# Three Strassen-style row pairs in the down projection, with the O-projection schedule, the sum tiles and the scratch buffers rearranged to match

A Trainium2 kernel in Tile, reviewed for correctness before it was run.

## The reference

~~~python
import jax, jax.numpy as jnp
from jax import lax
import numpy as np
D_MODEL = 2048
BATCH = 1
SEQ = 256
DEPTH = 1
MEM_LEN = 256
CONV_DIM = D_MODEL // 2
CONV_KERNEL = 31
SCONV_DIM = D_MODEL // 2
SCONV_KERNEL = 3
XATTN_DIM = D_MODEL // 2
XATTN_HEADS = 4
XATTN_HEAD_DIM = XATTN_DIM // XATTN_HEADS
N_BRANCH = 3
D_FF = 4 * D_MODEL
EPS = 1e-6
IN_SIZES = (CONV_DIM, CONV_DIM, SCONV_DIM, SCONV_DIM, SCONV_DIM, XATTN_DIM, N_BRANCH * D_MODEL)
IN_DIM = int(sum(IN_SIZES))
IN_SPLITS = tuple(int(v) for v in np.cumsum(IN_SIZES)[:-1])
kernel_name = "hybrid_conformer_shortconv_memxattn_block"
def rms_norm(x, g):
    xf = x.astype(jnp.float32)
    y = xf * lax.rsqrt(jnp.mean(xf * xf, axis=-1, keepdims=True) + EPS)
    return (y * g.astype(jnp.float32)).astype(x.dtype)
def layer_norm(x, g, b):
    xf = x.astype(jnp.float32)
    mu = jnp.mean(xf, axis=-1, keepdims=True)
    var = jnp.mean(jnp.square(xf - mu), axis=-1, keepdims=True)
    y = (xf - mu) * lax.rsqrt(var + EPS)
    return (y * g.astype(jnp.float32) + b.astype(jnp.float32)).astype(x.dtype)
def causal_depthwise_conv(u, w):
    k, c = w.shape
    return lax.conv_general_dilated(
        u, w[:, None, :].astype(u.dtype),
        window_strides=(1,), padding=[(k - 1, 0)],
        dimension_numbers=("NWC", "WIO", "NWC"),
        feature_group_count=c)
def memory_cross_attention(q, mem_n, w_kv):
    b, s, _ = q.shape
    m = mem_n.shape[1]
    kv = mem_n @ w_kv
    k, v = jnp.split(kv, 2, axis=-1)
    qh = q.reshape(b, s, XATTN_HEADS, XATTN_HEAD_DIM)
    kh = k.reshape(b, m, XATTN_HEADS, XATTN_HEAD_DIM)
    vh = v.reshape(b, m, XATTN_HEADS, XATTN_HEAD_DIM)
    scale = XATTN_HEAD_DIM ** -0.5
    scores = jnp.einsum("bshd,bmhd->bhsm", qh, kh).astype(jnp.float32) * scale
    probs = jax.nn.softmax(scores, axis=-1).astype(v.dtype)
    o = jnp.einsum("bhsm,bmhd->bshd", probs, vh)
    return o.reshape(b, s, XATTN_DIM)
def hybrid_layer(x, mem, g_mix_pre, w_in, conv_a_w, conv_a_b, ln_a_g, ln_a_b, w_a_out,
                 conv_b_w, w_b_out, g_mem, w_kv, w_x_out, w_o, g_mix_post,
                 g_mlp_pre, w_up, w_down, g_mlp_post):
    b, s, d = x.shape
    h = rms_norm(x, g_mix_pre)
    proj = h @ w_in
    a_val, a_gate, sb, sc, sx, q, gates = jnp.split(proj, IN_SPLITS, axis=-1)
    a = a_val * jax.nn.sigmoid(a_gate)
    a = causal_depthwise_conv(a, conv_a_w) + conv_a_b
    a = jax.nn.silu(layer_norm(a, ln_a_g, ln_a_b))
    y_a = a @ w_a_out
    u = causal_depthwise_conv(sc * sx, conv_b_w)
    y_b = (sb * u) @ w_b_out
    mem_n = rms_norm(mem, g_mem)
    y_x = memory_cross_attention(q, mem_n, w_kv) @ w_x_out
    g = jax.nn.sigmoid(gates).reshape(b, s, N_BRANCH, d)
    merged = g[:, :, 0] * y_a + g[:, :, 1] * y_b + g[:, :, 2] * y_x
    x = x + rms_norm(merged @ w_o, g_mix_post)
    h = rms_norm(x, g_mlp_pre)
    f = jnp.square(jax.nn.relu(h @ w_up)) @ w_down
    x = x + rms_norm(f, g_mlp_post)
    return x
def setup_inputs(seed: int = 0) -> dict:
    key = jax.random.key(seed)
    ks = jax.random.split(key, 24)
    f32 = jnp.float32
    def nrm(k, shape, scale):
        return jax.random.normal(k, shape, f32) * scale
    def gain(k, shape):
        return 1.0 + 0.02 * jax.random.normal(k, shape, f32)
    L, D = DEPTH, D_MODEL
    return {
        "x": nrm(ks[0], (BATCH, SEQ, D), 1.0),
        "mem": nrm(ks[1], (BATCH, MEM_LEN, D), 1.0),
        "g_mix_pre": gain(ks[2], (L, D)),
        "w_in": nrm(ks[3], (L, D, IN_DIM), D ** -0.5),
        "conv_a_w": nrm(ks[4], (L, CONV_KERNEL, CONV_DIM), CONV_KERNEL ** -0.5),
        "conv_a_b": nrm(ks[5], (L, CONV_DIM), 0.02),
        "ln_a_g": gain(ks[6], (L, CONV_DIM)),
        "ln_a_b": nrm(ks[7], (L, CONV_DIM), 0.02),
        "w_a_out": nrm(ks[8], (L, CONV_DIM, D), CONV_DIM ** -0.5),
        "conv_b_w": nrm(ks[9], (L, SCONV_KERNEL, SCONV_DIM), SCONV_KERNEL ** -0.5),
        "w_b_out": nrm(ks[10], (L, SCONV_DIM, D), SCONV_DIM ** -0.5),
        "g_mem": gain(ks[11], (L, D)),
        "w_kv": nrm(ks[12], (L, D, 2 * XATTN_DIM), D ** -0.5),
        "w_x_out": nrm(ks[13], (L, XATTN_DIM, D), XATTN_DIM ** -0.5),
        "w_o": nrm(ks[14], (L, D, D), D ** -0.5),
        "g_mix_post": gain(ks[15], (L, D)),
        "g_mlp_pre": gain(ks[16], (L, D)),
        "w_up": nrm(ks[17], (L, D, D_FF), D ** -0.5),
        "w_down": nrm(ks[18], (L, D_FF, D), D_FF ** -0.5),
        "g_mlp_post": gain(ks[19], (L, D)),
    }
def reference(x, mem, g_mix_pre, w_in, conv_a_w, conv_a_b, ln_a_g, ln_a_b, w_a_out,
              conv_b_w, w_b_out, g_mem, w_kv, w_x_out, w_o, g_mix_post,
              g_mlp_pre, w_up, w_down, g_mlp_post):
    for l in range(DEPTH):
        x = hybrid_layer(x, mem, g_mix_pre[l], w_in[l], conv_a_w[l], conv_a_b[l],
                         ln_a_g[l], ln_a_b[l], w_a_out[l], conv_b_w[l], w_b_out[l],
                         g_mem[l], w_kv[l], w_x_out[l], w_o[l], g_mix_post[l],
                         g_mlp_pre[l], w_up[l], w_down[l], g_mlp_post[l])
    return x
_drawn_inputs = setup_inputs
def setup_inputs(seed=0):
    import zlib
    import numpy as np
    out = dict(_drawn_inputs(seed))
    spreads = {}
    factors = {'conv_a_b': 3.23,
     'ln_a_g': 28.102,
     'ln_a_b': 30.125,
     'g_mem': 8.0,
     'g_mix_post': 3.691,
     'g_mlp_pre': 13.712,
     'g_mlp_post': 18.513}
    for name, (base, spread) in spreads.items():
        noise = np.random.default_rng([zlib.crc32(name.encode()), seed]).standard_normal(out[name].shape)
        drawn = base * np.exp(spread * noise) if base else spread * noise
        out[name] = __import__('jax').numpy.asarray(drawn.astype(out[name].dtype))
    for name, factor in factors.items():
        out[name] = (out[name] * factor).astype(out[name].dtype)
    return out
~~~

## The kernel before

This version passed the check below.

~~~python
from contextlib import ExitStack
import concourse.bass as bass
import concourse.tile as tile
from concourse import mybir
from concourse.masks import make_identity
from concourse._compat import with_exitstack
F32 = mybir.dt.float32
F32R = mybir.dt.float32r
BF16 = mybir.dt.bfloat16
AF = mybir.ActivationFunctionType
ALU = mybir.AluOpType
AX = mybir.AxisListType
P = 128
D = 2048
T = 256
KD = D // P
CH = 1024
NH = 4
HD = 256
FF = 8192
EPS = 1e-6
KA = 31
KB = 3
NC5 = 512
QS = HD ** -0.5
C_AV, C_AG, C_SB, C_SC, C_SX, C_Q, C_G = 0, 1024, 2048, 3072, 4096, 5120, 6144
V_MIX, V_MEM, V_MLP = 0, 16, 32
V_CAB, V_LNG, V_LNB = 48, 56, 64
V_CBW = 72
V_CAW = 96
V_N = 96 + KA * 8
TAPS = 3
X_PAIRS = ((0, 8), (1, 9), (2, 10))
GATES = ((0, 3), (2, 3), (0, 3))
O_PAIRS = ((0, 4), (1, 5), (2, 6))
D_PAIRS = ((0, 4), (1, 5))
TQ = ((0, 0), (1, 0), (0, 1), (1, 1))
LOOK = 4
PRIO = 400
RAW = 6
@with_exitstack
def tile_hybrid_block(ctx, tc, x, head, xT, mem, memT, vecs, w_in, w_a_out, w_b_out, w_kv, w_x_out, w_o,
                      g_mix_post, w_up, w_down, g_mlp_post, out):
    nc = tc.nc
    const = ctx.enter_context(tc.tile_pool(name="const", bufs=1))
    wp = ctx.enter_context(tc.tile_pool(name="wp", bufs=2))
    big = ctx.enter_context(tc.tile_pool(name="big", bufs=13))
    sm = ctx.enter_context(tc.tile_pool(name="sm", bufs=2))
    dram = ctx.enter_context(tc.tile_pool(name="dram", bufs=1, space=bass.MemoryType.DRAM))
    ps = ctx.enter_context(tc.tile_pool(name="ps", bufs=8, space=bass.MemoryType.PSUM))
    uid = [0]
    def name(p):
        uid[0] += 1
        return f"{p}_{uid[0]}"
    def bank():
        return ps.tile([P, 512], F32, tag="bank", name=name("bank"))
    def t8(shape, dt=F32):
        return big.tile(shape, dt, tag="t8", name=name("t8"))
    def t1k(cols=T, bufs=6):
        return sm.tile([P, cols], F32, tag=f"t{cols}", name=name("s"), bufs=bufs)
    def tiny(cols, bufs=12):
        return sm.tile([P, cols], F32, tag=f"tiny{cols}", name=name("y"), bufs=bufs)
    def mm(o, a, b, start, stop):
        nc.tensor.matmul(o, a, b, start=start, stop=stop)
    units = []
    ready = []
    pace = [None]
    def plan(w, row0, col0, nk=KD, sizes=None, gain=None):
        k = 0
        got = []
        for s in sizes or [2] * (nk // 2):
            units.append((w, row0 + k * P, col0, s, None if gain is None else gain + k))
            got.append((len(units) - 1, k, s))
            k += s
        return got
    def plan_rows(w, row0, col0, nk, pairs=(), lead=2, hold=0):
        taken = [k for p in pairs for k in p]
        rows = [("row", k, None) for k in range(nk) if k not in taken]
        parts = [(4 * j + at, what, k, j) for j, (k0, k1) in enumerate(pairs)
                 for what, k, at in (("first", k0, 0), ("second", k1, 1), ("outer", k0, 4.5), ("inner", k0, 6.5))]
        parts = [p[1:] for p in sorted(parts)]
        order, among = rows[:lead], rows[lead:-1]
        for n, p in enumerate(parts):
            while n >= hold and among and (len(among) - 0.5) * (len(parts) - hold) >= (len(rows) - 1 - lead) * (len(parts) - n):
                order.append(among.pop(0))
            order.append(p)
        got = []
        for what, k, j in order + among + rows[-1:]:
            units.append((w, row0 + k * P, col0, (what, j), None))
            got.append((what, k, j, len(units) - 1))
        return got, pairs
    held = {}
    def row_tiles():
        return (wp.tile([P, 2, NC5], F32R, tag="wh", name=name("wh"), bufs=5),
                wp.tile([P, 2, NC5], F32R, tag="wl", name=name("wl"), bufs=5))
    def fetch_row(w, r0, c0, what, j):
        part = slice(0, 2)
        if what == "inner":
            raw = held.pop(("first", j))
            del held["second", j]
        else:
            raw = wp.tile([P, 2, NC5], F32, tag="raw", name=name("raw"), bufs=RAW)
        if what == "outer":
            a, b = held["first", j], held["second", j]
            nc.vector.tensor_tensor(raw[:, 0], a[:, 1], b[:, 0], ALU.add)
            nc.vector.tensor_tensor(raw[:, 1], raw[:, 0], b[:, 1], ALU.add)
        elif what != "inner":
            nc.sync.dma_start(raw, w[r0:r0 + P, c0:c0 + 2 * NC5].rearrange("p (c n) -> p c n", c=2))
            held[what, j] = raw
            if what == "first":
                part = slice(1, 2)
        h, l = row_tiles()
        nc.scalar.copy(h[:, part], raw[:, part])
        pace[0] = nc.vector.tensor_tensor(l[:, part], raw[:, part], h[:, part].bitcast(F32), ALU.subtract).ins
        if what == "first":
            nc.gpsimd.dma_start(raw[:, 1], raw[:, 0], accum_op=ALU.add)
        elif what == "second":
            nc.gpsimd.dma_start(held["first", j][:, 0], raw[:, 0], accum_op=ALU.add)
        ready.append([(h[:, q], l[:, q]) for q in range(2)])
    def fetch_next():
        w, r0, c0, s, gain = units[len(ready)]
        if isinstance(s, tuple):
            return fetch_row(w, r0, c0, *s)
        raw = wp.tile([P, s, NC5], F32, tag="raw", name=name("raw"), bufs=RAW)
        nc.sync.dma_start(raw, w[r0:r0 + s * P, c0:c0 + NC5].rearrange("(k p) n -> p k n", p=P))
        h = wp.tile([P, s, NC5], F32R, tag="wh", name=name("wh"), bufs=5)
        l = wp.tile([P, s, NC5], F32R, tag="wl", name=name("wl"), bufs=5)
        if gain is None:
            nc.scalar.copy(h, raw)
            pace[0] = nc.vector.tensor_tensor(l, raw, h.bitcast(F32), ALU.subtract).ins
        else:
            for j in range(s):
                g = vec[:, gain + j:gain + j + 1]
                nc.scalar.mul(h[:, j, :], raw[:, j, :], g)
                pace[0] = nc.vector.scalar_tensor_tensor(l[:, j, :], raw[:, j, :], g, h[:, j, :].bitcast(F32),
                                                         ALU.mult, ALU.subtract).ins
        parts = [(h[:, j, :], l[:, j, :]) for j in range(s)]
        ready.append(parts)
    def fetch(upto):
        with tc.high_priority(offset=PRIO):
            while len(ready) <= min(upto, len(units) - 1):
                fetch_next()
    taps = []
    steps = []
    def between(ntaps=TAPS):
        if steps:
            steps.pop(0)()
        with tc.issue_after(pace[0]):
            for _ in range(min(ntaps, len(taps))):
                taps.pop(0)()
    def soon():
        return tc.high_priority(offset=2 * PRIO)
    def drain():
        while steps:
            steps.pop(0)()
    def in_unit(u):
        fetch(u + LOOK)
        return ready[u]
    def mm_channels(acc, k0, nk, parts, act, low_first, ts=None):
        lo = 0 if ts is None else ts.start
        both = [b.rearrange("p (h t) -> p h t", h=2) for b in acc]
        both = both if ts is None else [b[:, :, ts] for b in both]
        acts = [act(k0 + j) if ts is None else act(k0 + j)[:, :, ts] for j in range(len(parts))]
        def high():
            for j, (wh, wl) in enumerate(parts):
                for c in range(4):
                    mm(both[c], wh[:, c * P:(c + 1) * P], acts[j], k0 + j == 0 and lo == 0, k0 + j == nk - 1)
        def low():
            for j, (wh, wl) in enumerate(parts):
                for c in range(4):
                    mm(both[c][:, 0], wl[:, c * P:(c + 1) * P], acts[j][:, 0], False, False)
        for part in (low, high) if low_first else (high, low):
            part()
    def channels_first(group, act, nk=KD, late=None):
        acc = [bank() for _ in range(4)]
        turn = {u: (len(group) - n) % 2 == 1 for n, (u, k0, s) in enumerate(group)}
        turn[group[0][0]] = False
        lists = [group]
        if late is not None:
            lag = len(late) // 2
            lists = [group[lag:]]
            for t in range(2):
                for u, k0, s in group[:lag]:
                    w = in_unit(u)
                    mm_channels(acc, k0, nk, w, act, turn[u], slice(t * P, (t + 1) * P))
                    late.pop(0)()
        for u, k0, s in lists[0]:
            w = in_unit(u)
            mm_channels(acc, k0, nk, w, act, turn[u])
            if (k0 + s) % 4 == 0:
                between()
        return acc
    def mm_tokens(b, t, k, nk, wh, wl, a, cs=slice(0, NC5)):
        ts = slice(t * P, (t + 1) * P)
        b = b[:, :cs.stop - cs.start]
        mm(b, a[:, 0, ts], wh[:, cs], k == 0, False)
        mm(b, a[:, 0, ts], wl[:, cs], False, False)
        mm(b, a[:, 1, ts], wh[:, cs], False, k == nk - 1)
    def tokens_first(group, act, nk=KD, late=None, fine=False):
        acc = [bank() for _ in range(3 if fine else 2)]
        parts = [[(acc[0], slice(0, NC5))], [(acc[1], slice(0, NC5))]]
        if fine:
            parts[1] = [(acc[1], slice(0, T)), (acc[2], slice(T, NC5))]
        def do(group, t, parts):
            for u, k0, s in group:
                w = in_unit(u)
                for j in range(s):
                    for b, cs in parts:
                        mm_tokens(b, t, k0 + j, nk, *w[j], act(k0 + j), cs)
        for unit in group if late is None else group[:-4]:
            u, k0, s = unit
            w = in_unit(u)
            for j in range(s):
                for t in range(2):
                    for b, cs in parts[t]:
                        mm_tokens(b, t, k0 + j, nk, *w[j], act(k0 + j), cs)
            if (k0 + s) % 4 == 0:
                between()
        if late is not None:
            for t in range(2):
                do(group[-4:-2], t, parts[t])
                late.pop(0)(acc)
                for part in parts[t]:
                    do(group[-2:], t, [part])
                    late.pop(0)(acc)
        return acc
    def block(rows, act, forms=None, gathered=None):
        todo = []
        rows, pairs = rows
        def tile_of(k, t):
            return lambda: [act(k)[:, i, t * P:(t + 1) * P] for i in range(2)]
        def form(j, i):
            return lambda: [f[:, j, i, :] for f in forms]
        for what, k, j, u in rows:
            if what == "row":
                todo += [(u, f"C{t + 1}{2 - q}", tile_of(k, t), q) for t, q in TQ]
            elif what == "first":
                todo.append((u, "P1", tile_of(k, 0), 1))
            elif what == "second":
                todo += [(u, "C11", tile_of(k, 0), 1), (u, "C12", form(j, 3), 0)]
            elif what == "outer":
                todo += [(u, "P6", form(j, 1), 0), (u, "C21", tile_of(pairs[j][1], 1), 1)]
            else:
                todo += [(u, "Q5", form(j, 0), 1), (u, "P7", form(j, 2), 0)]
        todo[:8] = sorted(todo[:8], key=lambda x: x[1])
        last = {x[1]: i for i, x in enumerate(todo)}
        end = max((i for c, i in last.items() if c[0] != "C"), default=None)
        acc = {}
        for i, (u, c, a, q) in enumerate(todo):
            wh, wl = in_unit(u)[q]
            ah, al = a()
            first = c not in acc
            if first:
                acc[c] = bank()
            mm(acc[c], ah, wh, first, False)
            mm(acc[c], ah, wl, False, False)
            mm(acc[c], al, wh, False, i == last[c])
            if i == end:
                with soon():
                    gathered(acc)
            if i % 8 == 7:
                between()
        return acc
    def t512():
        return sm.tile([P, NC5], F32, tag="u512", name=name("u"), bufs=3)
    def gather(acc, sums):
        p1, u2 = sums(0, 1), t512()
        nc.scalar.copy(p1, acc["P1"])
        nc.vector.tensor_tensor(u2, acc["P6"], p1, ALU.add)
        nc.vector.tensor_tensor(sums(1, 1), acc["P7"], u2, ALU.add)
        nc.vector.tensor_tensor(sums(0, 0), acc["Q5"], u2, ALU.subtract)
        nc.vector.tensor_tensor(sums(1, 0), acc["Q5"], sums(1, 1), ALU.subtract)
    def gather_add(acc, sums):
        p1, u3 = t512(), t512()
        nc.scalar.copy(p1, acc["P1"])
        nc.vector.tensor_tensor(sums(0, 1), acc["P1"], sums(0, 1), ALU.add)
        nc.vector.tensor_tensor(p1, acc["P6"], p1, ALU.add)
        nc.vector.tensor_tensor(u3, acc["P7"], p1, ALU.add)
        nc.vector.tensor_tensor(p1, acc["Q5"], p1, ALU.subtract)
        nc.vector.tensor_tensor(sums(1, 1), sums(1, 1), u3, ALU.add)
        nc.vector.tensor_tensor(u3, acc["Q5"], u3, ALU.subtract)
        nc.vector.tensor_tensor(sums(0, 0), sums(0, 0), p1, ALU.add)
        nc.vector.tensor_tensor(sums(1, 0), sums(1, 0), u3, ALU.add)
    def halves(b, dst):
        t = t1k()
        nc.scalar.copy(t, b[:, T:])
        nc.vector.tensor_tensor(dst, b[:, :T], t, ALU.add)
    def split(src, dst_h, dst_l):
        nc.scalar.copy(dst_h, src)
        nc.vector.tensor_tensor(dst_l, src, dst_h.bitcast(F32), ALU.subtract)
    def pair(tiles):
        return lambda k: tiles[k // 4][:, k % 4]
    g_gate, g_y, g_up, g_dn = {}, {}, {}, {}
    g_q = [plan(w_in, 0, C_Q + i * NC5, sizes=[1, 1] + [2] * 7 if i == 0 else None) for i in range(2)]
    g_k, g_v, g_ag, g_av = [None] * 2, [None] * 2, [None] * 2, [None] * 2
    def plan_conformer(i):
        g_ag[i] = plan(w_in, 0, C_AG + i * NC5)
        g_av[i] = plan(w_in, 0, C_AV + i * NC5)
    plan_conformer(0)
    plan_conformer(1)
    for i in range(2):
        g_k[i] = plan(w_kv, 0, i * NC5)
        g_v[i] = plan(w_kv, 0, CH + i * NC5)
    def lagged(b, w):
        for n in range(2):
            g_gate[b, n] = plan_rows(w_in, 0, C_G + b * D + n * 2 * NC5, KD, X_PAIRS[:GATES[b][n]])
            g_y[b, n] = plan_rows(w, 0, n * 2 * NC5, 8)
    g_sc, g_sx, g_sb = [], [], []
    lagged(2, w_x_out)
    for i in range(2):
        g_sc.append(plan(w_in, 0, C_SC + i * NC5))
        g_sx.append(plan(w_in, 0, C_SX + i * NC5))
        g_sb.append(plan(w_in, 0, C_SB + i * NC5))
    lagged(1, w_b_out)
    lagged(0, w_a_out)
    g_o = [plan_rows(w_o, 0, 0, KD, O_PAIRS, hold=5), None] + [plan(w_o, 0, n * NC5) for n in (2, 3)]
    for blk in range(4):
        for g in range(4):
            g_up[blk, g] = plan(w_up, 0, blk * D + g * NC5, gain=V_MLP)
        for n in range(2):
            if blk < 3 or n == 0:
                g_dn[blk, n] = plan_rows(w_down, blk * D, n * 2 * NC5, KD, D_PAIRS, lead=4)
    for n in (2, 3):
        g_dn[3, n] = plan(w_down, 3 * D, n * NC5)
    vec = const.tile([P, V_N], F32, name="vec")
    ones = const.tile([P, P], F32, name="ones")
    nc.vector.memset(ones, 1.0)
    warm = const.tile([P, 1], F32, name="warm")
    nc.scalar.activation(warm, ones[:, 0:1], AF.Square)
    raws = {}
    def load_T(src, goff, tiles, k0, n):
        if src is head:
            both = t8([P, 1 + T])
            nc.sync.dma_start(both, head)
            raw = both[:, 1:].rearrange("p (k t) -> p k t", k=1)
        else:
            raw = t8([P, n, T])
            nc.sync.dma_start(raw, src[k0 * P:(k0 + n) * P, :].rearrange("(k p) t -> p k t", p=P))
        raws.setdefault(goff, []).append(raw)
        if k0 % 4 == 0:
            tiles.append(t8([P, 4, 2, T], F32R))
        for j in range(n):
            k = k0 + j
            g = both[:, 0:1] if src is head else vec[:, goff + k:goff + k + 1]
            hl = tiles[k // 4][:, k % 4]
            nc.scalar.mul(hl[:, 0, :], raw[:, j, :], g)
            nc.vector.scalar_tensor_tensor(hl[:, 1, :], raw[:, j, :], g, hl[:, 0, :].bitcast(F32),
                                           ALU.mult, ALU.subtract)
    xt, mt = [], []
    load_T(head, V_MIX, xt, 0, 1)
    fetch_next()
    nc.sync.dma_start(vec[:, :V_CAB], vecs[:, :V_CAB])
    fetch_next()
    for k0, n, nf in ((1, 3, 1), (4, 4, 2), (8, 4, 2), (12, 4, 2)):
        load_T(xT, V_MIX, xt, k0, n)
        for _ in range(nf):
            fetch_next()
    xg, mg = pair(xt), pair(mt)
    nc.sync.dma_start(vec[:, V_CAB:], vecs[:, V_CAB:])
    ident = const.tile([P, P], F32, name="ident")
    make_identity(nc, ident)
    mhalf = const.tile([P, 2], F32, name="mhalf")
    nc.gpsimd.memset(mhalf, -0.5)
    mean = [None]
    def rsqrt_mean(ssq, n, cols=2):
        v = tiny(cols)
        mean[0] = nc.vector.tensor_scalar(v, ssq, 1.0 / n, EPS, ALU.mult, ALU.add).ins
        r = tiny(cols)
        nc.gpsimd.tensor_tensor(r, v, mhalf[:, :cols], ALU.pow)
        return r
    def over_partitions(r, dst):
        b = bank()
        for t in range(2):
            dg = t1k(P, bufs=2)
            nc.vector.tensor_scalar(dg, ident, r[:, t:t + 1], None, ALU.mult)
            mm(b[:, t * P:(t + 1) * P], ones, dg, t == 0, t == 1)
        nc.vector.tensor_copy(dst, b[:, :T])
    def square_sum(goff, j, acc):
        raw = raws[goff][j]
        nc.scalar.activation(raw, raw, AF.Square)
        d = t1k() if j else acc
        nc.vector.tensor_reduce(d, raw.rearrange("p k t -> p t k"), AX.X, ALU.add)
        if j:
            nc.vector.tensor_tensor(acc, acc, d, ALU.add)
    def token_rsqrt(acc, n):
        b = bank()
        for t in range(2):
            mm(b[:, t:t + 1], acc[:, t * P:(t + 1) * P], ones[:, 0:1], t == 0, t == 1)
        return rsqrt_mean(b[:, 0:2], n)
    qt, kt, vt, oT, r_of = [None] * 2, [None] * 2, [None] * 2, [None] * 2, {}
    rx_bc = const.tile([P, T], F32, name="rx_bc")
    rm_bc = const.tile([P, T], F32, name="rm_bc")
    qsc = const.tile([P, 2], F32, name="qsc")
    nqsc = const.tile([P, 2], F32, name="nqsc")
    def queries(i, banks):
        qt[i] = t8([P, 4, 2, T], F32R)
        for c, b in enumerate(banks):
            s = t1k()
            halves(b, s)
            split(s, qt[i][:, c, 0, :], qt[i][:, c, 1, :])
    def keys(i, banks):
        kt[i] = t8([P, 4, 2, T], F32R)
        for c, b in enumerate(banks):
            s = t1k()
            halves(b, s)
            s2 = t1k()
            nc.vector.tensor_tensor(s2, s, rm_bc, ALU.mult)
            split(s2, kt[i][:, c, 0, :], kt[i][:, c, 1, :])
    def values(i, banks):
        vt[i] = v = t8([P, 2, 2, NC5], F32R)
        rm = r_of["m"]
        for m_, b in enumerate(banks):
            nc.scalar.mul(v[:, m_, 0, :], b, rm[:, m_:m_ + 1])
            nc.vector.scalar_tensor_tensor(v[:, m_, 1, :], b, rm[:, m_:m_ + 1], v[:, m_, 0, :].bitcast(F32),
                                           ALU.mult, ALU.subtract)
    def stats_x():
        r_of["x"] = rx = token_rsqrt(rx_bc, D)
        nc.vector.tensor_scalar(qsc, rx, QS, None, ALU.mult)
        nc.vector.tensor_scalar(nqsc, rx, -QS, None, ALU.mult)
    def stats_m():
        r_of["m"] = token_rsqrt(rm_bc, D)
    def attention(i, hd):
        st = {}
        def scores():
            sc = bank()
            for t in range(2):
                ts = slice(t * P, (t + 1) * P)
                o = sc[:, t * T:(t + 1) * T]
                for c in range(2):
                    q, kk = qt[i][:, 2 * hd + c], kt[i][:, 2 * hd + c]
                    mm(o, q[:, 0, ts], kk[:, 0], t == 0 and c == 0, False)
                    mm(o, q[:, 0, ts], kk[:, 1], False, False)
                    mm(o, q[:, 1, ts], kk[:, 0], False, t == 1 and c == 1)
            mx = tiny(2)
            nc.vector.tensor_reduce(mx, sc.rearrange("p (t m) -> p t m", t=2), AX.X, ALU.max)
            nb = tiny(2)
            nc.vector.tensor_tensor(nb, mx, nqsc, ALU.mult)
            st["pr"] = pr = t1k(2 * T, bufs=2)
            z = tiny(2)
            for t in range(2):
                nc.scalar.activation(pr[:, t * T:(t + 1) * T], sc[:, t * T:(t + 1) * T], AF.Exp,
                                     bias=nb[:, t:t + 1], scale=qsc[:, t:t + 1], accum_out=z[:, t:t + 1])
            rz = tiny(2)
            nc.vector.reciprocal(rz, z)
            for t in range(2):
                nc.vector.tensor_scalar(pr[:, t * T:(t + 1) * T], pr[:, t * T:(t + 1) * T], rz[:, t:t + 1], None,
                                        ALU.mult)
        def turn():
            pT = bank()
            for t in range(2):
                for m_ in range(2):
                    nc.tensor.transpose(pT[:, m_ * T + t * P:m_ * T + (t + 1) * P],
                                        st["pr"][:, t * T + m_ * P:t * T + (m_ + 1) * P], ident)
            st["pt"] = pt = sm.tile([P, 2, 2, T], F32R, tag="pt", name=name("pt"), bufs=1)
            split(pT.rearrange("p (m t) -> p m t", m=2), pt[:, :, 0, :], pt[:, :, 1, :])
        def mix():
            pt, v = st["pt"], vt[i]
            if hd == 0:
                oT[i] = t8([P, 4, 2, T], F32R)
            banks = []
            for c in range(2):
                b = bank()
                cs = slice((2 * hd + c) * P, (2 * hd + c + 1) * P)
                mm(b, v[:, 0, 0, cs], pt[:, 0], True, False)
                mm(b[:, :T], v[:, 0, 1, cs], pt[:, 0, 0], False, False)
                mm(b[:, :T], v[:, 1, 1, cs], pt[:, 1, 0], False, False)
                mm(b, v[:, 1, 0, cs], pt[:, 1], False, True)
                banks.append(b)
            for c, b in enumerate(banks):
                s = t1k()
                halves(b, s)
                split(s, oT[i][:, 2 * hd + c, 0, :], oT[i][:, 2 * hd + c, 1, :])
        return scores, turn, mix
    a_pad = big.tile([P, 8, KA - 1 + T], F32, tag="apad", name="a_pad", bufs=1)
    nc.gpsimd.memset(a_pad[:, :, 0:KA - 1], 0.0)
    conv = t8([P, 8, T])
    def tap(c, k):
        w = vec[:, V_CAW + k * 8 + c:V_CAW + k * 8 + c + 1]
        src = a_pad[:, c, k:k + T]
        if k == 0:
            nc.vector.tensor_scalar(conv[:, c, :], src, w, vec[:, V_CAB + c:V_CAB + c + 1], ALU.mult, ALU.add)
        else:
            nc.vector.scalar_tensor_tensor(conv[:, c, :], src, w, conv[:, c, :], ALU.mult, ALU.add)
    def conformer_in(i):
        sg = t8([P, 4, T])
        for c, b in enumerate(channels_first(g_ag[i], xg)):
            s = t1k()
            halves(b, s)
            nc.vector.tensor_tensor(s, s, rx_bc, ALU.mult)
            nc.scalar.activation(s, s, AF.Sigmoid)
            nc.vector.tensor_tensor(sg[:, c, :], s, rx_bc, ALU.mult)
        for c, b in enumerate(channels_first(g_av[i], xg)):
            s = t1k()
            halves(b, s)
            nc.vector.tensor_tensor(a_pad[:, i * 4 + c, KA - 1:], s, sg[:, c, :], ALU.mult)
        taps.extend(lambda c=c, k=k: tap(c, k) for k in range(KA) for c in range(4 * i, 4 * i + 4))
    def mem_part(k):
        load_T(memT, V_MEM, mt, 4 * k, 4)
    def sq_x(*parts):
        for j in parts:
            square_sum(V_MIX, j, rx_bc)
    def sq_m(j):
        square_sum(V_MEM, j, rm_bc)
    queries(0, channels_first(g_q[0], xg))
    steps += [lambda: sq_x(0, 1), lambda: sq_x(2, 3), lambda: sq_x(4), stats_x, lambda: over_partitions(r_of["x"], rx_bc),
              lambda: mem_part(0), lambda: mem_part(1), lambda: mem_part(2), lambda: mem_part(3),
              lambda: sq_m(0), lambda: sq_m(1), lambda: sq_m(2), lambda: sq_m(3), stats_m,
              lambda: over_partitions(r_of["m"], rm_bc)]
    queries(1, channels_first(g_q[1], xg))
    conformer_in(0)
    conformer_in(1)
    drain()
    keys(0, channels_first(g_k[0], mg))
    values(0, tokens_first(g_v[0], mg))
    a0, a1 = attention(0, 0), attention(0, 1)
    steps += [lambda: None, a0[0], a1[0], a0[1], a0[2], a1[1], a1[2]]
    keys(1, channels_first(g_k[1], mg))
    values(1, tokens_first(g_v[1], mg))
    drain()
    a0, a1 = attention(1, 0), attention(1, 1)
    steps += [lambda: None, a0[0], a1[0], a0[1], a0[2], a1[1], a1[2]]
    m = [None, None]
    def quarter_sums(tiles, pairs, into):
        n = len(pairs)
        f = t8([P, n, 4, P])
        both = t8([P, 2, n, T])
        for i in range(2):
            k = pairs[0][i]
            hl = tiles[k // 4][:, k % 4:k % 4 + n]
            nc.vector.tensor_tensor(both[:, i], hl[:, :, 0, :].bitcast(F32), hl[:, :, 1, :].bitcast(F32), ALU.add)
        a11, a21, a12, a22 = (both[:, i, :, t * P:(t + 1) * P] for i in range(2) for t in range(2))
        nc.vector.tensor_tensor(f[:, :, 0, :], a21, a22, ALU.subtract)
        nc.vector.tensor_tensor(f[:, :, 1, :], f[:, :, 0, :], a11, ALU.subtract)
        nc.vector.tensor_tensor(f[:, :, 2, :], a11, a21, ALU.subtract)
        nc.vector.tensor_tensor(f[:, :, 3, :], a12, f[:, :, 1, :], ALU.add)
        fh, fl = t8([P, n, 4, P], F32R), t8([P, n, 4, P], F32R)
        split(f, fh, fl)
        into.extend([fh, fl])
    xf, of = [], []
    def gates(b, n):
        s = t8([P, 2, 2, NC5])
        acc = block(g_gate[b, n], xg, xf, lambda acc: gather(acc, lambda t, q: s[:, t, q, :]))
        with soon():
            for t, q in TQ:
                src = acc[f"C{t + 1}{2 - q}"]
                if GATES[b][n]:
                    nc.vector.tensor_tensor(s[:, t, q, :], src, s[:, t, q, :], ALU.add)
                    src = s[:, t, q, :]
                nc.scalar.activation(s[:, t, q, :], src, AF.Sigmoid, scale=r_of["x"][:, t:t + 1])
        return s
    def out_of(b, n, act, s):
        acc = block(g_y[b, n], act)
        if b == 2:
            m[n] = t8([P, 2, 2, NC5])
        for t, q in TQ:
            y, mn, sn = acc[f"C{t + 1}{2 - q}"], m[n][:, q, t, :], s[:, t, q, :]
            if b == 2:
                nc.vector.tensor_tensor(mn, y, sn, ALU.mult)
            else:
                nc.vector.tensor_tensor(sn, y, sn, ALU.mult)
                nc.vector.tensor_tensor(mn, mn, sn, ALU.add)
    def branch(b, act, behind=lambda n: None, amid=lambda n: None):
        for n in range(2):
            s = gates(b, n)
            if n == 0:
                drain()
            amid(n)
            out_of(b, n, act, s)
            behind(2 * n)
            behind(2 * n + 1)
    steps.append(lambda: quarter_sums(xt, X_PAIRS, xf))
    branch(2, pair(oT))
    uT = [None, None]
    for i in range(2):
        cx = t8([P, 4, KB - 1 + T])
        nc.gpsimd.memset(cx[:, :, 0:KB - 1], 0.0)
        for c, b in enumerate(channels_first(g_sc[i], xg)):
            s = t1k()
            halves(b, s)
            nc.vector.tensor_tensor(cx[:, c, KB - 1:], s, rx_bc, ALU.mult)
        for c, b in enumerate(channels_first(g_sx[i], xg)):
            s = t1k()
            halves(b, s)
            nc.vector.tensor_tensor(s, s, rx_bc, ALU.mult)
            nc.vector.tensor_tensor(cx[:, c, KB - 1:], cx[:, c, KB - 1:], s, ALU.mult)
        u = t8([P, 4, T])
        for c in range(4):
            for k in range(KB):
                w = vec[:, V_CBW + k * 8 + i * 4 + c:V_CBW + k * 8 + i * 4 + c + 1]
                if k == 0:
                    nc.vector.tensor_scalar(u[:, c, :], cx[:, c, 0:T], w, None, ALU.mult)
                else:
                    nc.vector.scalar_tensor_tensor(u[:, c, :], cx[:, c, k:k + T], w, u[:, c, :], ALU.mult, ALU.add)
            nc.vector.tensor_tensor(u[:, c, :], u[:, c, :], rx_bc, ALU.mult)
        banks = channels_first(g_sb[i], xg)
        uT[i] = t8([P, 4, 2, T], F32R)
        for c, b in enumerate(banks):
            s = t1k()
            halves(b, s)
            nc.vector.tensor_tensor(s, s, u[:, c, :], ALU.mult)
            split(s, uT[i][:, c, 0, :], uT[i][:, c, 1, :])
    aT = [None, None]
    ln = {}
    def every_channel(v):
        return v.rearrange("p (o t) -> p o t", o=1).broadcast_to([P, 8, T])
    def channel_sum(src):
        ln["s"] = s = t1k()
        nc.vector.tensor_reduce(s, src.rearrange("p c t -> p t c"), AX.X, ALU.add)
    def ln_mean():
        b = bank()
        mm(b[:, :T], ones, ln["s"], True, True)
        mu = t1k()
        nc.vector.tensor_scalar(mu, b[:, :T], 1.0 / CH, None, ALU.mult)
        nc.vector.tensor_tensor(conv, conv, every_channel(mu), ALU.subtract)
    def ln_square():
        sq = t8([P, 8, T])
        nc.scalar.activation(sq, conv, AF.Square)
        channel_sum(sq)
    def ln_var():
        ln["r"] = token_rsqrt(ln["s"], CH)
    def ln_scale():
        bc = t1k()
        over_partitions(ln["r"], bc)
        nc.vector.tensor_tensor(conv, conv, every_channel(bc), ALU.mult)
    def swish():
        sg = t8([P, 8, T])
        for c in range(8):
            g, bb = vec[:, V_LNG + c:V_LNG + c + 1], vec[:, V_LNB + c:V_LNB + c + 1]
            nc.scalar.activation(sg[:, c, :], conv[:, c, :], AF.Sigmoid, bias=bb, scale=g)
            nc.vector.tensor_scalar(conv[:, c, :], conv[:, c, :], g, bb, ALU.mult, ALU.add)
        nc.vector.tensor_tensor(conv, conv, sg, ALU.mult)
    def ln_out(i):
        aT[i] = t8([P, 4, 2, T], F32R)
        split(conv[:, i * 4:(i + 1) * 4, :], aT[i][:, :, 0, :], aT[i][:, :, 1, :])
    branch(1, pair(uT))
    while taps:
        taps.pop(0)()
    steps += [lambda: channel_sum(conv), ln_mean, ln_square, ln_var, ln_scale, swish, lambda: ln_out(0),
              lambda: ln_out(1)]
    merged = [None] * 4
    def turn_merged(n):
        mtile = t8([P, 4, 2, T], F32R)
        for j in range(2):
            b = bank()
            bv = b.rearrange("p (k t) -> p k t", k=2)
            for k in range(2):
                for t in range(2):
                    nc.tensor.transpose(bv[:, k, t * P:(t + 1) * P],
                                        m[n // 2][:, n % 2, t, (2 * j + k) * P:(2 * j + k + 1) * P], ident)
            split(bv, mtile[:, 2 * j:2 * j + 2, 0, :], mtile[:, 2 * j:2 * j + 2, 1, :])
        merged[n] = mtile
    def sums_for_o(n):
        if n == 1:
            steps.append(lambda: quarter_sums(merged, O_PAIRS, of))
    branch(0, lambda k: pair(aT)(k), behind=lambda n: steps.append(lambda: turn_merged(n)), amid=sums_for_o)
    xr, x2 = [], []
    gp = a_pad.rearrange("p c t -> p (c t)")[:, :D]
    nc.sync.dma_start(gp, g_mix_post.partition_broadcast(P))
    for t in range(2):
        xr.append(t8([P, D]))
        nc.sync.dma_start(xr[t], x[t * P:(t + 1) * P, :])
        x2.append(t8([P, D]))
    sso = [const.tile([P, 4], F32, name=f"sso{t}") for t in range(2)]
    ss2 = [const.tile([P, 4], F32, name=f"ss2{t}") for t in range(2)]
    ssf = [const.tile([P, 4 + t], F32, name=f"ssf{t}") for t in range(2)]
    def junk():
        return sm.tile([P, NC5], BF16, tag="junk", name=name("junk"), bufs=2)
    def after_o(n, t, b):
        ns = slice(n * NC5, (n + 1) * NC5)
        nc.scalar.activation(junk(), b, AF.Square, accum_out=sso[t][:, n:n + 1])
        nc.vector.tensor_tensor(x2[t][:, ns], b, gp[:, ns], ALU.mult)
    def row_rsqrt(ss):
        q = tiny(1)
        nc.vector.tensor_reduce(q, ss, AX.X, ALU.add)
        return rsqrt_mean(q, D, cols=1)
    h2 = [t8([P, 4, 2, T], F32R) for _ in range(4)]
    def residual(t):
        ro = row_rsqrt(sso[t])
        for n in range(4):
            ns = slice(n * NC5, (n + 1) * NC5)
            nc.vector.scalar_tensor_tensor(x2[t][:, ns], x2[t][:, ns], ro, xr[t][:, ns], ALU.mult, ALU.add)
    def turn_x2(t, n):
        b = bank()
        bv = b.rearrange("p (k t) -> p k t", k=4)
        ts = slice(t * P, (t + 1) * P)
        for k in range(4):
            kk = n * 4 + k
            nc.tensor.transpose(bv[:, k, :], x2[t][:, kk * P:(kk + 1) * P], ident)
        with soon():
            split(bv, h2[n][:, :, 0, ts], h2[n][:, :, 1, ts])
    def o_part(t, q):
        return x2[t][:, q * NC5:(q + 1) * NC5]
    acc = block(g_o[0], pair(merged), of, lambda acc: gather(acc, o_part))
    for t, q in TQ:
        nc.vector.tensor_tensor(o_part(t, q), acc[f"C{t + 1}{2 - q}"], o_part(t, q), ALU.add)
        after_o(q, t, o_part(t, q))
    for t, b in enumerate(tokens_first(g_o[2], pair(merged))):
        after_o(2, t, b)
    drain()
    def o_0a(acc):
        pass
    def o_0b(acc):
        with soon():
            after_o(3, 0, acc[0])
            residual(0)
    def o_1a(acc):
        turn_x2(0, 0)
        turn_x2(0, 1)
    def o_1b(acc):
        with soon():
            after_o(3, 1, acc[1])
            residual(1)
        turn_x2(0, 2)
        turn_x2(0, 3)
    tokens_first(g_o[3], pair(merged), late=[o_0a, o_0b, o_1a, o_1b])
    turns = [lambda n=n: turn_x2(1, n) for n in range(4)]
    r2 = tiny(2)
    r2_bc = rm_bc
    def stats_2():
        for t in range(2):
            for n in range(4):
                ns = slice(n * NC5, (n + 1) * NC5)
                nc.scalar.activation(junk(), x2[t][:, ns], AF.Square, accum_out=ss2[t][:, n:n + 1])
            q = tiny(1)
            nc.vector.tensor_reduce(q, ss2[t], AX.X, ALU.add)
            v = tiny(1)
            nc.vector.tensor_scalar(v, q, 1.0 / D, EPS, ALU.mult, ALU.add)
            nc.gpsimd.tensor_tensor(r2[:, t:t + 1], v, mhalf[:, :1], ALU.pow)
    gq = a_pad.rearrange("p c t -> p (c t)")[:, :D]
    def load_gq():
        nc.sync.dma_start(gq, g_mlp_post.partition_broadcast(P))
    x2_kept = [dram.tile([P, D], F32, tag=f"x2{t}", name=f"x2_kept{t}") for t in range(2)]
    def keep_x2():
        for t in range(2):
            nc.sync.dma_start(x2_kept[t], x2[t])
    late_rf = []
    acc2 = [t8([P, D]) for _ in range(2)]
    def after_down(blk, n, t, b, c0=0, c1=NC5):
        b = b[:, :c1 - c0]
        ns = slice(n * NC5 + c0, n * NC5 + c1)
        nc.vector.tensor_tensor(acc2[t][:, ns], b, acc2[t][:, ns], ALU.add)
        if blk == 3:
            j = n + (c0 > 0)
            nc.scalar.activation(junk()[:, c0:c1], acc2[t][:, ns], AF.Square, accum_out=ssf[t][:, j:j + 1])
            nc.vector.tensor_tensor(res[t][:, ns], acc2[t][:, ns], gq[:, ns], ALU.mult)
    def finish(t, rf, c0, c1):
        ns = slice(c0, c1)
        nc.vector.scalar_tensor_tensor(res[t][:, ns], res[t][:, ns], rf, x2[t][:, ns], ALU.mult, ALU.add)
        nc.sync.dma_start(out[t * P:(t + 1) * P, ns], res[t][:, ns])
    def down_sums(fd, j, qa, qb):
        s = t512().rearrange("p (i t) -> p i t", i=4)
        nc.vector.tensor_tensor(s[:, 0, :], qa[:, P:], qb[:, P:], ALU.subtract)
        nc.vector.tensor_tensor(s[:, 1, :], s[:, 0, :], qa[:, :P], ALU.subtract)
        nc.vector.tensor_tensor(s[:, 2, :], qa[:, :P], qa[:, P:], ALU.subtract)
        nc.vector.tensor_tensor(s[:, 3, :], qb[:, :P], s[:, 1, :], ALU.add)
        split(s, fd[:, 0, j], fd[:, 1, j])
    for blk in range(4):
        f, kept = [], []
        fd = t8([P, 2, len(D_PAIRS), 4, P], F32R)
        for g in range(4):
            first = blk == 0 and g == 0
            if first:
                steps += [stats_2, lambda: over_partitions(r2, r2_bc), keep_x2, load_gq]
            banks = channels_first(g_up[blk, g], pair(h2),
                                   late=turns if first else None)
            ft = t8([P, 4, 2, T], F32R)
            for c, b in enumerate(banks):
                s = t1k()
                halves(b, s)
                nc.vector.scalar_tensor_tensor(s, s, 0.0, r2_bc, ALU.max, ALU.mult)
                paired = c < len(D_PAIRS)
                q = (sm.tile([P, T], F32, tag="kept", name=name("q"), bufs=len(D_PAIRS)) if g == 0 and paired else t1k())
                nc.vector.tensor_tensor(q, s, s, ALU.mult)
                split(q, ft[:, c, 0, :], ft[:, c, 1, :])
                if g == 0 and paired:
                    kept.append(q)
                elif g == 1 and paired:
                    down_sums(fd, c, kept[c], q)
            f.append(ft)
        if blk == 3:
            res = [t8([P, D]) for _ in range(2)]
            for t in range(2):
                x2[t] = t8([P, D])
                nc.sync.dma_start(x2[t], x2_kept[t])
        forms = [fd[:, i] for i in range(2)]
        for n in range(2 if blk < 3 else 1):
            def part(t, q):
                return acc2[t][:, (2 * n + q) * NC5:(2 * n + q + 1) * NC5]
            acc = block(g_dn[blk, n], pair(f), forms,
                        lambda acc: gather(acc, part) if blk == 0 else gather_add(acc, part))
            for t, q in TQ:
                after_down(blk, 2 * n + q, t, acc[f"C{t + 1}{2 - q}"])
        for n in (2, 3) if blk == 3 else ():
            if n == 3:
                def none(acc):
                    pass
                def d_0(acc):
                    after_down(3, 3, 0, acc[0])
                    rf = row_rsqrt(ssf[0])
                    for n in range(3):
                        finish(0, rf, n * NC5, (n + 1) * NC5)
                    late_rf.append(rf)
                def d_1a(acc):
                    after_down(3, 3, 1, acc[1], 0, T)
                def d_1(acc):
                    after_down(3, 3, 1, acc[2], T, NC5)
                    rf = row_rsqrt(ssf[1])
                    with tc.issue_after(mean[0]):
                        finish(0, late_rf[0], 3 * NC5, D)
                    for c0, c1 in ((0, 256), (256, 768), (768, 1408), (1408, D)):
                        finish(1, rf, c0, c1)
                tokens_first(g_dn[blk, n], pair(f), late=[none, d_0, none, d_1a, d_1], fine=True)
            else:
                for t, b in enumerate(tokens_first(g_dn[blk, n], pair(f))):
                    after_down(blk, n, t, b)
def _layout(inputs):
    import numpy as np
    def arr(n):
        return np.asarray(inputs[n])
    def cols(v):
        return v.reshape(-1, P).T
    x, mem = arr("x")[0], arr("mem")[0]
    caw, cbw = arr("conv_a_w")[0], arr("conv_b_w")[0]
    vecs = np.concatenate(
        [cols(arr("g_mix_pre")[0]), cols(arr("g_mem")[0]), cols(arr("g_mlp_pre")[0]), cols(arr("conv_a_b")[0]),
         cols(arr("ln_a_g")[0]), cols(arr("ln_a_b")[0]), cols(cbw), cols(caw)], axis=1)
    head = np.concatenate([arr("g_mix_pre")[0][:P, None], x.T[:P]], axis=1)
    arrays = {"x": x, "head": head, "xT": x.T, "mem": mem, "memT": mem.T, "vecs": vecs}
    for n in ("w_in", "w_a_out", "w_b_out", "w_kv", "w_x_out", "w_o", "g_mix_post", "w_up", "w_down", "g_mlp_post"):
        arrays[n] = arr(n)[0]
    return {f"in_{n}": np.ascontiguousarray(a) for n, a in arrays.items()}
def kernel(**inputs):
    import concourse.bacc as bacc
    from concourse.bass_utils import run_bass_kernel_spmd
    arrays = _layout(inputs)
    nc = bacc.Bacc("TRN2", target_bir_lowering=False, num_devices=1)
    args = [nc.dram_tensor(n, a.shape, mybir.dt.from_np(a.dtype), kind="ExternalInput").ap()
            for n, a in arrays.items()]
    args.append(nc.dram_tensor("out_0", (T, D), F32, kind="ExternalOutput").ap())
    with tile.TileContext(nc) as tc:
        tile_hybrid_block(tc, *args)
    r = run_bass_kernel_spmd(nc, [arrays], core_ids=[0])
    return r.results[0]["out_0"].reshape(1, T, D)
~~~

## The change

The change extends the paired-row scheme, which replaces eight quarter products with seven, from two to three pairs in every down-projection block. The larger quarter sums no longer fit one 8 KiB tile, so the high and low parts get a `t8` tile each, and a `u512` buffer is dropped to pay for the extra `kept` row. In the O projection, the plain rows are held back until more pair parts have been issued. The last two transposes of the merged activations move one slot later to suit.

~~~diff
--- before.py
+++ after.py
@@ -32,9 +32,9 @@
 TAPS = 3
 X_PAIRS = ((0, 8), (1, 9), (2, 10))
 GATES = ((0, 3), (2, 3), (0, 3))
 O_PAIRS = ((0, 4), (1, 5), (2, 6))
-D_PAIRS = ((0, 4), (1, 5))
+D_PAIRS = ((0, 4), (1, 5), (2, 6))
 TQ = ((0, 0), (1, 0), (0, 1), (1, 1))
 LOOK = 4
 PRIO = 400
 RAW = 6
@@ -261,9 +261,9 @@
             if i % 8 == 7:
                 between()
         return acc
     def t512():
-        return sm.tile([P, NC5], F32, tag="u512", name=name("u"), bufs=3)
+        return sm.tile([P, NC5], F32, tag="u512", name=name("u"), bufs=2)
     def gather(acc, sums):
         p1, u2 = sums(0, 1), t512()
         nc.scalar.copy(p1, acc["P1"])
         nc.vector.tensor_tensor(u2, acc["P6"], p1, ALU.add)
@@ -312,9 +312,9 @@
         g_sx.append(plan(w_in, 0, C_SX + i * NC5))
         g_sb.append(plan(w_in, 0, C_SB + i * NC5))
     lagged(1, w_b_out)
     lagged(0, w_a_out)
-    g_o = [plan_rows(w_o, 0, 0, KD, O_PAIRS, hold=5), None] + [plan(w_o, 0, n * NC5) for n in (2, 3)]
+    g_o = [plan_rows(w_o, 0, 0, KD, O_PAIRS, hold=8), None] + [plan(w_o, 0, n * NC5) for n in (2, 3)]
     for blk in range(4):
         for g in range(4):
             g_up[blk, g] = plan(w_up, 0, blk * D + g * NC5, gain=V_MLP)
         for n in range(2):
@@ -689,8 +689,9 @@
         with soon():
             split(bv, h2[n][:, :, 0, ts], h2[n][:, :, 1, ts])
     def o_part(t, q):
         return x2[t][:, q * NC5:(q + 1) * NC5]
+    steps.insert(0, lambda: None)
     acc = block(g_o[0], pair(merged), of, lambda acc: gather(acc, o_part))
     for t, q in TQ:
         nc.vector.tensor_tensor(o_part(t, q), acc[f"C{t + 1}{2 - q}"], o_part(t, q), ALU.add)
         after_o(q, t, o_part(t, q))
@@ -752,12 +753,12 @@
         nc.vector.tensor_tensor(s[:, 0, :], qa[:, P:], qb[:, P:], ALU.subtract)
         nc.vector.tensor_tensor(s[:, 1, :], s[:, 0, :], qa[:, :P], ALU.subtract)
         nc.vector.tensor_tensor(s[:, 2, :], qa[:, :P], qa[:, P:], ALU.subtract)
         nc.vector.tensor_tensor(s[:, 3, :], qb[:, :P], s[:, 1, :], ALU.add)
-        split(s, fd[:, 0, j], fd[:, 1, j])
+        split(s, fd[0][:, j], fd[1][:, j])
     for blk in range(4):
         f, kept = [], []
-        fd = t8([P, 2, len(D_PAIRS), 4, P], F32R)
+        fd = [t8([P, len(D_PAIRS), 4, P], F32R) for _ in range(2)]
         for g in range(4):
             first = blk == 0 and g == 0
             if first:
                 steps += [stats_2, lambda: over_partitions(r2, r2_bc), keep_x2, load_gq]
@@ -781,13 +782,12 @@
             res = [t8([P, D]) for _ in range(2)]
             for t in range(2):
                 x2[t] = t8([P, D])
                 nc.sync.dma_start(x2[t], x2_kept[t])
-        forms = [fd[:, i] for i in range(2)]
         for n in range(2 if blk < 3 else 1):
             def part(t, q):
                 return acc2[t][:, (2 * n + q) * NC5:(2 * n + q + 1) * NC5]
-            acc = block(g_dn[blk, n], pair(f), forms,
+            acc = block(g_dn[blk, n], pair(f), fd,
                         lambda acc: gather(acc, part) if blk == 0 else gather_add(acc, part))
             for t, q in TQ:
                 after_down(blk, 2 * n + q, t, acc[f"C{t + 1}{2 - q}"])
         for n in (2, 3) if blk == 3 else ():
~~~

## The check

The check is the build for the chip, then a run in the instruction-level simulator with its race detector on. The run must end, and the outputs must be finite and agree with the reference within bounds. The ways it can end:

A. it passes
B. a data race: two accesses to the same memory (SBUF, PSUM or DRAM) that nothing orders, a PSUM bank conflict among them
C. a semaphore race: a wait that different increments can meet, or an increment or clear that is not ordered with a wait and can change what the wait sees
D. deadlock or hang: instructions wait on each other for ever, whether the build finds the cycle, the simulator stops, or the run times out
E. NaN or inf turns up in an output or on the way
F. wrong values: finite, but they differ from the reference by more than the check allows
G. a read of memory that was never written or still holds another tile's data, or an access out of bounds
H. the build refuses the kernel: no space, an operand or instruction that the hardware rules do not allow, or a check of the builder such as low-precision accumulation
I. the chip stops the program with an error

## The review, before the run

**Down-projection indices and values.** `D_PAIRS` now holds (2,6). `paired = c < len(D_PAIRS)` keeps c = 0..2 from g = 0 and combines them with the same c from g = 1, which are rows c and 4+c. The four sums in `down_sums` match those in `quarter_sums`. `fd[0][:, j]` has shape [P,4,P], and `block` indexes `f[:, j, i, :]` correctly. Safe.

**SBUF space.** Each `fd` tile is 3·4·128·4 = 6144 B and fits an 8 KiB slot. `kept` grows by 1 KiB and `u512` shrinks by 2 KiB, so the net is smaller. Safe.

**`u512` with two buffers.** `gather_add` needs two, while `gather` and `down_sums` need one each. None is held across another. Safe.

**`t8` slots in the MLP.** `h2` 4, `acc2` 2, `fd` 2 and `ft` 4 make 12 of 13. In block 3 `h2` is dead before `x2` and `res` are needed, so that is 12 again. This is tighter but drains in code order.

**Raw tiles.** The order F0 S0 F1 O0 S1 I0 F2 O1 S2 keeps at most about four raws held out of `RAW = 6`. The accumulating DMAs and their readers go through tracked tiles. Safe.

**O projection, row availability.** With `hold=8` the order is rows 3, 7, then F0 S0 F1 O0 S1 I0 F2 O1 S2, rows 8, 9, I1, 10, 11, O2, 12, I2, 13, 14, 15. At entry `steps` holds `turn_merged(2)` and `turn_merged(3)`. The inserted no-op moves them from i = 7 and 15 to i = 15 and 23. Row 8 starts at i = 23 and row 12 at i = 43, so `merged[...]` is never `None` during tracing. `of` was filled during the preceding `out_of`.

**O projection, PSUM banks.** This place deserves the least trust. `ps` has 8 banks.
- i = 0..7 opens C11, C12, C21 and C22.
- i = 8 opens P1 and i = 12 opens P6, making six.
- After i = 15, `turn_merged(2)` takes the last two and returns them after its splits.
- i = 16 and 17 (I0) open Q5 and P7, making eight.
- After i = 23, `turn_merged(3)` calls `bank()` with all eight live.

Before the change `turn_merged(3)` ran after i = 15, with six open, and fitted exactly.

Whether a bank can come back first depends on what frees each one:
- The C banks also accumulate rows 12 to 15. Those rows need `merged[3]`, which is the output of `turn_merged(3)`.
- P1, P6, Q5 and P7 are read only in `gather`. Its first instruction is `nc.scalar.copy(p1, acc["P1"])`, and the other reads need `p1` or values derived from it.

P1 is complete after F2 (i = 18), so reordering might seem able to issue that copy early. However, `p1` is `o_part(0, 1)`, a slice of `x2[0]`. That is a `t8` tile which nothing has written yet; calling `t8()` gave it no slot. `mtile` in `turn_merged(3)` is also `t8`, and its first write is earlier in the code. First writes within a tag keep code order, so `x2[0]` cannot be written before `mtile`.

The cycle is as follows:
1. The transposes of `turn_merged(3)` wait for a bank.
2. A bank waits for the copy of P1 into `x2[0]`.
3. That copy waits for the first write of `mtile`.
4. That write waits for the transposes.

The raised priority of `soon()` does not change the order within a tag. The build should find this.

**Other blocks with steps.** `gates(0,1)` runs its turns at i = 7 and 15 with at most five banks open. `gates(2,0)` and `gates(0,0)` have no pairs. The down-projection blocks run with `steps` empty. None of them has this problem.

**Numerics.** One more pair adds some cancellation in fp32 sums that are split high and low. The O and gate projections already use three pairs.

Chances: A 0.19, B 0.02, C 0.01, D 0.71, E 0.01, F 0.02, G 0.01, H 0.02, I 0.01.

Forecast: D.

## The result

The version deadlocked.

~~~text
DeadlockException: Deadlock detected!
Tile bank_1335_7140 (needed by I-7141, InstMatmult from kernel.py::648) is waiting for a slot of tag 'bank' of pool 'ps' (bufs=8); all of that tag's slots are held by bank_1292_6977, bank_1296_6991, bank_1297_6998, bank_1298_7005, bank_1302_7019, bank_1311_7050, bank_1321_7091, bank_1322_7095.
Tile wh_1359_7278 (needed by I-7280, InstTensorCopy from kernel.py::129) is waiting for a slot of tag 'wh' of pool 'wp' (bufs=5); all of that tag's slots are held by wh_1341_7184, wh_1346_7212, wh_1349_7230, wh_1352_7242, wh_1355_7260.
Tile raw_1382_7402 (needed by I-7403, InstDMACopy from kernel.py::125) is waiting for a slot of tag 'raw' of pool 'wp' (bufs=6); all of that tag's slots are held by raw_1358_7276, raw_1361_7294, raw_1364_7312, raw_1373_7348, raw_1376_7366, raw_1379_7384.
If the tiles on a line above must be live at the same time, raise bufs= for their tag or give some of them another tag.
  line 840, in kernel: with tile.TileContext(nc) as tc:
~~~

## The repair

A later version passed the same check. Against the failing version:

~~~diff
--- before.py
+++ after.py
@@ -313,7 +313,7 @@
         g_sb.append(plan(w_in, 0, C_SB + i * NC5))
     lagged(1, w_b_out)
     lagged(0, w_a_out)
-    g_o = [plan_rows(w_o, 0, 0, KD, O_PAIRS, hold=8), None] + [plan(w_o, 0, n * NC5) for n in (2, 3)]
+    g_o = [plan_rows(w_o, 0, 0, KD, O_PAIRS, hold=5), None] + [plan(w_o, 0, n * NC5) for n in (2, 3)]
     for blk in range(4):
         for g in range(4):
             g_up[blk, g] = plan(w_up, 0, blk * D + g * NC5, gain=V_MLP)
@@ -552,13 +552,14 @@
         acc = block(g_y[b, n], act)
         if b == 2:
             m[n] = t8([P, 2, 2, NC5])
-        for t, q in TQ:
-            y, mn, sn = acc[f"C{t + 1}{2 - q}"], m[n][:, q, t, :], s[:, t, q, :]
-            if b == 2:
-                nc.vector.tensor_tensor(mn, y, sn, ALU.mult)
-            else:
-                nc.vector.tensor_tensor(sn, y, sn, ALU.mult)
-                nc.vector.tensor_tensor(mn, mn, sn, ALU.add)
+        with soon():
+            for t, q in TQ:
+                y, mn, sn = acc[f"C{t + 1}{2 - q}"], m[n][:, q, t, :], s[:, t, q, :]
+                if b == 2:
+                    nc.vector.tensor_tensor(mn, y, sn, ALU.mult)
+                else:
+                    nc.vector.tensor_tensor(sn, y, sn, ALU.mult)
+                    nc.vector.tensor_tensor(mn, mn, sn, ALU.add)
     def branch(b, act, behind=lambda n: None, amid=lambda n: None):
         for n in range(2):
             s = gates(b, n)
@@ -690,7 +691,6 @@
             split(bv, h2[n][:, :, 0, ts], h2[n][:, :, 1, ts])
     def o_part(t, q):
         return x2[t][:, q * NC5:(q + 1) * NC5]
-    steps.insert(0, lambda: None)
     acc = block(g_o[0], pair(merged), of, lambda acc: gather(acc, o_part))
     for t, q in TQ:
         nc.vector.tensor_tensor(o_part(t, q), acc[f"C{t + 1}{2 - q}"], o_part(t, q), ALU.add)
~~~

## Which parts matter

Each of these was run through the same check:

- only the part of the repair at lines 316 to 316 (from `g_o = [plan_rows(w_o, 0, 0, KD, O_PAIRS, hold=8), None] + [plan(w_o, 0`) of the failing version: deadlocked, as before
- only the part of the repair at lines 555 to 561 (from `for t, q in TQ:`) of the failing version: deadlocked, as before
- only the part of the repair at lines 693 to 693 (from `steps.insert(0, lambda: None)`) of the failing version: passed the check

## Why

**The lines.** `steps.insert(0, lambda: None)` puts an empty step ahead of `turn_merged(2)` and `turn_merged(3)`. `block` calls `between()` when `i % 8 == 7`, so the two turns move from i = 7 and 15 to i = 15 and 23.

**The banks, in code order.** Counting `name()` calls through `block(g_o[0], ...)` from the first holder, taken as C11, reproduces the message:

| i | tile | product |
|---|---|---|
| 0, 2, 4, 6 | 1292, 1296, 1297, 1298 | C11, C12, C21, C22 |
| 8 | 1302 | P1 |
| 12 | 1311 | P6 |
| after 15 | 1316, 1317 | `turn_merged(2)`, released again |
| 16, 17 | 1321, 1322 | Q5, P7 |
| after 23 | 1335 | first bank of `turn_merged(3)` |

Each fetched unit accounts for three names, or two for an "inner" one. The eight holders are the four C banks and the four pair banks. Line 648 is the transpose in `turn_merged`.

**Why no holder lets go.** All eight holders are first written before `bank_1335_7140`, but their last uses come after it in the code.
- The C banks still need rows 12 to 15, and those rows read `merged[3]`, which `turn_merged(3)` produces.
- The pair banks are read in `gather`, which is traced after i = 48. Its first instruction is `nc.scalar.copy(p1, acc["P1"])`, where `p1` is `o_part(0, 1)`, part of `x2[0]`. That is the first write of this `t8` tile.
- The `mtile` of `turn_merged(3)` is also `t8`. Its first write, the `split` after the transposes, comes earlier in the code. Tiles of one tag are first written in code order, so `x2[0]` must wait for `mtile`.

The transposes therefore wait for a bank, and a pair bank waits for `gather`. The copy in `gather` waits for `mtile`, and `mtile` waits for the transposes.

The `wh` line supports this. The count gives `wh` 1306, 1338 and 1343 to the last "first", "outer" and "inner" units, and none of the three is held any longer, though the later 1355 has a slot. The pair products had thus finished, and only `gather` stood between the pair banks and their release.

The `wh` and `raw` lines are consequences. The held `wh` tiles belong to rows 12 to 15 (1341, 1346, 1349, 1352) and to the next group's first unit (1355). Rows 12 to 15 need `merged[3]`. The next group's banks come after `bank_1335_7140` in the same tag.

**What the repair does.** Removing `steps.insert(0, lambda: None)` alone passed. `turn_merged(3)` then runs after i = 15 with six banks open and takes the last two. Its splits free them, and Q5 and P7 open at i = 16 and 17. This removes the cycle and does not merely silence the check.

`hold=5` alone still deadlocked. The two orders agree through the first "inner" unit, so Q5 and P7 open at i = 16 and 17 either way, and all eight banks are open after i = 23. The `with soon():` around the loop in `out_of` also deadlocked alone. Neither part is needed to pass.

`D_PAIRS`, the two `fd` tiles and `bufs=2` for `u512` are all present in the passing one-part run, so they do not cause the deadlock on their own.

**Not settled.** The message has no `t8` line, so the `x2[0]`-behind-`mtile` link is read from the ordering rule and not printed. What `hold=5` and `soon()` contribute, in speed for example, is not shown.

## On a chip

The build raises the exception while it assigns slots, so no program exists for a chip to run. This rests on the traceback through line 840. The message's advice to raise `bufs=` is not open for this tag: a `[P, 512]` F32 tile is 2 KiB per partition, and the Trainium skill's page "PSUM — Partial Sum Buffer" gives eight banks of 2 KiB per partition, all of which the pool already uses.

## The review in hindsight

The review was right in letter and cause. The first deciding step was counting open banks at each call of `between()`: "After i = 23, `turn_merged(3)` calls `bank()` with all eight live." It compared this with the earlier version, where the same call found six open.

The second step was harder. A full pool is not yet a deadlock, and P1 is complete at i = 18, so an early copy could have freed a bank. The review raised that escape itself and closed it: `p1` is a slice of `x2[0]`, `calling t8() gave it no slot`, and `mtile` comes earlier in the order of first writes within `t8`. The tile numbers in the message agree with its bank trace, position by position.

It also noted that `merged[...]` is never `None` during tracing. Delaying the step is therefore legal in Python, and the failure that was seen was over slots. Its clearing of the `fd`, `u512` and `D_PAIRS` changes was borne out by the run that removed only the inserted step and passed.

## What to carry to other kernels

When a deferred step moves to a later slot in a product loop, recount the PSUM banks open at its new position, including accumulators opened in between. If the pool is full there, follow each holder to its last reader and ask whether that reader needs the step's output, or must first write a tile of a tag whose earlier tile the step itself writes. A one-line delay can close such a cycle; in these runs neither the row order nor a raised priority alone undid it.
